# A change to a kernel

A Trainium2 kernel in raw Bass. Each change is traced through the code before it is run; then its result is given, and at the end why.

## The inputs

From the reference program:

~~~python
D_MODEL = 1024
BATCH = 1
SEQ = 512
DEPTH = 1
GRID_W = 64
CTX_LEN = 256
D_MIX = D_MODEL
RET_DIM = 64
RET_WIDTH = D_MIX // 2
RET_HEADS = RET_WIDTH // RET_DIM
RWKV_DIM = 64
RWKV_WIDTH = D_MIX - RET_WIDTH
RWKV_HEADS = RWKV_WIDTH // RWKV_DIM
DECAY_LORA = 64
ICLR_LORA = 64
GATE_LORA = 128
CHUNK = 128
CONV_W = 3
N_EXPERTS = 16
EC_CAPACITY = 2
D_EXPERT = D_MODEL
ROPE_BASE = 10000.0
NORM_EPS = 1e-6
RWKV_GN_EPS = 64e-5
RET_COLS = 5 * RET_WIDTH
RWKV_SPLITS = (RWKV_WIDTH, RWKV_WIDTH, RWKV_WIDTH, DECAY_LORA, DECAY_LORA, ICLR_LORA, GATE_LORA, GATE_LORA)
RWKV_COLS = sum(RWKV_SPLITS)
D_IN = RET_COLS + RWKV_COLS
DEPTH_2 = 2
N_MIXERS = 3
HEAD_DIM = 64
EPS = 1e-6
NEG_INF = -1e30
A_HEADS = D_MODEL // HEAD_DIM
A_WINDOWS = (128, 512, 2048)
A_DILATIONS = (1, 4, 16)
A_GROUPS = len(A_WINDOWS)
ROPE_THETA = 500000.0
ROPE_DIMS = HEAD_DIM // 4
B_CONV_WIDTH = 3
C_Q_HEADS = D_MODEL // HEAD_DIM
C_KV_HEADS = 4
C_THETA = 10000.0
Q_BLOCK = 128
D_FF = 4 * D_MODEL
def setup_inputs(seed=0):
    out = dict(first_inputs(seed))
    for name, value in second_inputs(seed + 1).items():
        if name != "x":
            out[name + "_2"] = value
    return out
def setup_inputs(seed=0):
    import zlib
    import numpy as np
    out = dict(_drawn_inputs(seed))
    spreads = {}
    factors = {'rwkv_lnx_b': 8.0,
     'norm1_2': 2.787,
     'a_q_gain_2': 8.0,
     'a_k_gain_2': 8.0,
     'norm2_2': 3.792}
    for name, (base, spread) in spreads.items():
        noise = np.random.default_rng([zlib.crc32(name.encode()), seed]).standard_normal(out[name].shape)
        drawn = base * np.exp(spread * noise) if base else spread * noise
        out[name] = __import__('jax').numpy.asarray(drawn.astype(out[name].dtype))
    for name, factor in factors.items():
        out[name] = (out[name] * factor).astype(out[name].dtype)
    return out
~~~

## The kernel

This version passes the check below. Parts that the changes do not touch are left out, as marked.

~~~python
from contextlib import ExitStack
import numpy as np
import concourse.bass as bass
from concourse import mybir
F32 = mybir.dt.float32
F32R = mybir.dt.float32r
U32 = mybir.dt.uint32
ALU = mybir.AluOpType
ACT = mybir.ActivationFunctionType
AX = mybir.AxisListType.X
P = 128
D = 1024
KD = D // P
T = 512
TC = 256
TA = T + TC
NT = T // P
NTC = TC // P
HD = 64
CH = 64
# ... lines 21 to 26 left out
RW_W = 512
# ... lines 28 to 33 left out
PW = 256
ROWS = 2
WIDE = 512
HK = KD // 2
HALO = 64
DECAY = float(np.exp(-0.5))
class Buffers:
    pass
class Tally:
    def __init__(self, sem):
        self.sem, self.n = sem, 0
# ... lines 45 to 53 left out
class Stream:
    def __init__(self, nc, slots, lo, hi, full, used, hi_ready, lo_ready):
        self.nc, self.slots, self.lo, self.hi = nc, slots, lo, hi
        self.full, self.used, self.hi_ready, self.lo_ready = full, used, hi_ready, lo_ready
        self.panels, self.landed, self.shape, self.order, self.split = [], [], [], [], []
        self.slot, self.before = [], []
# ... lines 60 to 64 left out
        first = len(self.panels)
# ... lines 66 to 83 left out
    def add(self, *pieces, split=True, row=PW, n_slot=SLOTS):
        self.place(pieces, (pieces[0][0].shape[0] // P, row, sum(src.shape[1] for src, _ in pieces)), split, n_slot)
# ... lines 86 to 88 left out
    def add_matrix(self, w, rows, c0, c1, split=True, n_slot=SLOTS):
        for c in range(c0, c1, PW):
            self.add((w[rows:rows + D, c:min(c + PW, c1)], 0), split=split, n_slot=n_slot)
    def add_wide(self, w, rows, c0, c1):
        for c in range(c0, c1, WIDE):
            for r in range(rows, rows + D, D // 2):
                self.add((w[r:r + D // 2, c:c + WIDE], 0), row=WIDE)
    def view(self, buf, p, used=False):
        k, row, w = self.shape[p]
        v = buf[:, 0:k * row].rearrange("p (k n) -> p k n", k=k)
        return v[:, :, 0:w] if used else v
    def load_until(self, sp, n):
        while self.loaded < len(self.panels) and self.before[self.loaded] < n and self.slot[self.loaded] < self.usable:
            p, s = self.loaded, self.slot[self.loaded]
            if self.before[p] >= 0:
                sp.wait_ge(self.used, self.before[p] + 1)
            for src, c in self.panels[p]:
                if c is None:
                    sp.dma_start(self.slots[s], src).then_inc(self.full[s], 16)
                    continue
                w = src.shape[1]
                sp.dma_start(self.view(self.slots[s], p)[:, :, c:c + w],
                             src.rearrange("(k p) n -> p k n", p=P)).then_inc(self.full[s], 16)
            self.loaded += 1
    def round_until(self, act, n):
        while self.rounded < len(self.split) and self.split[self.rounded] < n:
            q = self.rounded
            p = self.split[q]
            act.wait_ge(self.full[self.slot[p]], self.landed[p])
            if q >= 2:
                act.wait_ge(self.used, self.split[q - 2] + 1)
            self.nc.scalar.copy(self.view(self.hi[:, q % 2], p, True),
                                self.view(self.slots[self.slot[p]], p, True)).then_inc(self.hi_ready, 1)
            self.rounded += 1
    def reduce_until(self, pool, n):
        while self.reduced < len(self.split) and self.split[self.reduced] < n:
            q = self.reduced
            p = self.split[q]
            s = self.slot[p]
            pool.wait_ge(self.hi_ready, q + 1)
            self.nc.gpsimd.tensor_tensor(self.view(self.lo[:, s], p, True), self.view(self.slots[s], p, True),
                                         self.view(self.hi[:, q % 2], p, True).bitcast(F32), ALU.subtract).then_inc(self.lo_ready, 1)
            self.reduced += 1
# ... lines 132 to 136 left out
    def take_split(self, pe):
        p = self.taken
        q = self.order[p]
        pe.wait_ge(self.lo_ready, q + 1)
        self.taken += 1
        return self.view(self.hi[:, q % 2], p), self.view(self.lo[:, self.slot[p]], p)
# ... lines 143 to 147 left out
def dense_half(nc, dst, left, right, r):
    for a, b in ((0, 0), (0, 1), (1, 0)):
        for k in range(HK):
            last = nc.tensor.matmul(dst, left(a, HK * r + k), right(b, k), start=(r + a + b + k == 0),
                                    stop=(r == 1 and a == 1 and k == HK - 1))
    return last
def consts():
# ... lines 155 to 159 left out
    row, column = i[:, None] % CH, i[None, 0:CH]
    low = [np.zeros((P, 2, CH), f) for _ in range(9)]
# ... lines 162 to 213 left out
def param_rows(a):
    rows = [[("c", 8, a["c"]), ("c_ctx", 8, a["c_ctx"]), ("b_mod", 48, a["b_mod"]), ("gains", 32, a["norm_gains"])],
# ... lines 216 to 235 left out
def front(nc, g, a, h_all, h_hi, h_lo):
    sem, st = g.sem, g.stream
    p0, n_panel = st.taken, 2 * D // PW
# ... lines 239 to 243 left out
    copied = sem("params_copied")
# ... lines 245 to 256 left out
    rounded = sem("pre_mix_rounded")
    step = Tally(sem("front_steps"))
    rows = param_rows(a)
# ... lines 260 to 277 left out
        part = [tmp.enter_context(nc.psum_tensor(f"mod_part{i}", [66, P], F32)) for i in range(2)]
        mod_acc = [tmp.enter_context(nc.psum_tensor(f"mod_acc{i}", [P, n_panel, 2], F32)) for i in range(2)]
        acc = [tmp.enter_context(nc.psum_tensor(f"pre_mix_t{i}", [P, T], F32)) for i in range(3)]
# ... lines 281 to 411 left out
class TokenNorm:
    def __init__(self, nc, g, tmp, name, x, banks, gain, permuted, out=None, shift=None, hi=None, lo=None, xn=None, junk=None):
        sb = lambda n, s: tmp.enter_context(nc.sbuf_tensor(name + n, s, F32))
        self.nc, self.g, self.x, self.banks, self.gain, self.shift = nc, g, x, banks, gain, shift
        self.out, self.hi, self.lo = out, hi, lo
# ... lines 417 to 423 left out
        self.rounded = g.sem(name + "_rounded")
# ... lines 425 to 473 left out
class PostNorm:
    def __init__(self, nc, g, tmp, name, col, y, row, banks):
        sb = lambda n, s: tmp.enter_context(nc.sbuf_tensor(name + n, s, F32))
        self.nc, self.g, self.col, self.y, self.row, self.banks = nc, g, col, y, row, banks
        self.diag_ready = g.sem(name + "_diag_ready")
        self.spread = g.sem(name + "_spread")
        self.copied = g.sem(name + "_row_copied")
        self.squared = g.sem(name + "_squares")
        self.taken = g.sem(name + "_taken")
# ... lines 483 to 489 left out
    def spread_out(self, dve):
        self.nc.vector.tensor_tensor(self.diag[:], self.g.ident[:].unsqueeze(1).to_broadcast([P, KD, P]),
                                     self.col.unsqueeze(2).to_broadcast([P, KD, P]), ALU.mult).then_inc(self.diag_ready, 1)
    def rows(self, pe):
        pe.wait_ge(self.diag_ready, 1)
        for h in range(2):
            last = self.nc.tensor.matmul(self.banks[h], self.g.ones[:], self.diag[:, 4 * h:4 * h + 4].rearrange("p k c -> p (k c)"),
                                         start=True, stop=True)
        last.then_inc(self.spread, 1)
# ... lines 499 to 524 left out
    def add(self, dve, j, x, x_ready):
        c = self.rs[:, j:j + 1]
        dve.wait_ge(self.rooted, j + 1)
        self.step.link(dve, self.nc.vector.reciprocal(c, self.rt[:, j:j + 1]))
        dve.wait_ge(self.taken, self.ahead(j, 1) + 1)
        halves = x[:, j].rearrange("p (c t) -> p c t", c=2)
        self.nc.vector.scalar_tensor_tensor(halves, self.y[:, j], c, halves, ALU.mult, ALU.add).then_inc(x_ready, 1)
def retention_inputs(nc, g, hT, q_tok, k_tok, v_tok, gates, rope, loads):
    sem, st = g.sem, g.stream
    p0 = st.taken
    n_panel = RET_COLS // PW
# ... lines 536 to 540 left out
    with ExitStack() as tmp, nc.Block() as block:
        acc = [tmp.enter_context(nc.psum_tensor(f"ret_in{i}", [P, 512], F32)) for i in range(8)]
        prod = [tmp.enter_context(nc.sbuf_tensor(f"ret_rope{i}", [P, NT, RET_H, 32], F32)) for i in range(2)]
        parts = [(q_tok, NT), (k_tok, NTC + NT), (v_tok, NTC + NT)]
# ... lines 545 to 613 left out
    sem = g.sem
# ... lines 615 to 623 left out
        acc = [tmp.enter_context(nc.psum_tensor(f"ret_t{i}", [P, 4, P], F32)) for i in range(2)]
# ... lines 625 to 686 left out
    sem = g.sem
# ... lines 688 to 815 left out
def conv(nc, dve, step, g, idx, out, parts, n=P):
# ... lines 817 to 828 left out
def rwkv_project(nc, g, hT, low, rkv, loads, prep_of):
    sem, st = g.sem, g.stream
    p0 = st.taken
# ... lines 832 to 837 left out
    banks = [(5, 0, 1, 2), (3, 4, 5, 0), (1, 2, 3, 4), (5, 0, 1, 2)]
    convolved = [(0, 6, 12, 12), (15, 18, 30, 30), (30, 33, 45, 45), (45, 48, 60, 60)]
    with ExitStack() as tmp, nc.Block() as block:
        acc = [tmp.enter_context(nc.psum_tensor(f"rw_in{i}", [P, T], F32)) for i in range(6)]
        prep_banks = [tmp.enter_context(nc.psum_tensor(f"rw0_p{i}", [P, T], F32)) for i in range(2)]
# ... lines 843 to 889 left out
        def _(dve):
# ... lines 891 to 896 left out
            def pair(hp):
                v, kv, k, r = (acc[i] for i in banks[hp])
                dve.wait_ge(keyed, hp + 1)
                conv(nc, dve, step, g, 4 + hp, rkv[hp].k, [(k[:], TC, T), (kv[:, 0:TC], 0, TC)])
                conv(nc, dve, step, g, 8 + hp, rkv[hp].v, [(v[:], TC, T), (kv[:, TC:T], 0, TC)])
                dve.wait_ge(st.used, p0 + 2 * hp + 4)
                conv(nc, dve, step, g, hp, rkv[hp].r, [(r[:], 0, T)])
# ... lines 904 to 945 left out
class RwkvPrep:
    def __init__(self, nc, g, hp, f, low, par, restart, temps, banks):
        nm = f"rw{hp}_"
        self.nc, self.g, self.hp, self.f, self.low, self.par, self.restart = nc, g, hp, f, low, par, restart
        self.banks = banks
# ... lines 951 to 1045 left out
    def accumulate(self, dve, d):
# ... lines 1047 to 1056 left out
        V.tensor_tensor(e2, e0, sg, ALU.subtract).then_inc(self.exps_in, 1)
# ... lines 1058 to 1069 left out
    def keep_bonus(self, dve):
        dve.wait_ge(self.sums_done, 2)
        self.nc.vector.tensor_tensor(self.f.bonus, self.banks[0][0][:], self.f.v[:, self.lat], ALU.mult).then_inc(self.bonus_kept, 1)
# ... lines 1073 to 1088 left out
class RwkvOut:
    def __init__(self, nc, g, hp, f, low, par, latT, banks):
        nm = f"rwo{hp}_"
        self.nc, self.g, self.hp, self.f, self.low, self.par, self.latT, self.banks = nc, g, hp, f, low, par, latT, banks
# ... lines 1093 to 1097 left out
        self.square_summed = g.sem(nm + "square_sums")
# ... lines 1099 to 1105 left out
    def load(self, sp):
        sp.dma_start(self.f.g2, self.par.g2_rows[:, :, self.hp * P:(self.hp + 1) * P]).then_inc(self.g2_loaded, 16)
# ... lines 1108 to 1112 left out
    def square_sums(self, pe):
        for d in range(2):
            pe.wait_ge(self.squared, d + 1)
            self.nc.tensor.matmul(self.banks[1][d][:], self.g.headsum[:], self.sq[:, d], start=True, stop=True).then_inc(self.square_summed, 1)
    def gates(self, pe):
        pe.wait_ge(self.g2_loaded, 16)
        for d in range(2):
            if self.shared:
                pe.wait_ge(self.vared, d + 1)
            self.nc.tensor.matmul(self.banks[2][d][:], self.f.g2[:, d], self.low.gl[:, d], start=True, stop=True).then_inc(self.gated, 1)
# ... lines 1123 to 1159 left out
class ModPanels:
    def __init__(self, nc, g, hp, rows, part, banks):
        nm = f"rwm{hp}_"
        self.nc, self.g, self.hp, self.rows = nc, g, hp, rows
        self.n_panel = D // PW
        self.p0 = g.stream.taken
# ... lines 1166 to 1169 left out
        self.part = part[0:98, 0:self.n_panel * HD].rearrange("r (n c) -> r n c", n=self.n_panel)
# ... lines 1171 to 1181 left out
    def keep(self, act):
        act.wait_ge(self.g.stream.used, self.p0 + self.n_panel)
# ... lines 1184 to 1192 left out
    def add(self, dve):
        V, g, hp, step = self.nc.vector, self.g, self.hp, self.step
        dve.wait_ge(self.turned, 1)
        c0 = (2 + hp) * KD
        for ins in mod_add(self.nc, g, c0, self.turn):
            step.mark(ins)
        step.settle(dve)
        gains = lambda i: g.cols[:, g.col["gains"] + i * KD:g.col["gains"] + (i + 1) * KD]
        if hp == 2:
            step.link(dve, V.tensor_scalar(g.ffn_scale[:], g.mod[:, c0:c0 + KD, :], 1.0, None, ALU.add))
# ... lines 1203 to 1209 stand in the diff
    LV = 5
    pe_done = [sem(nm + f"pe_jobs{d}") for d in range(2)]
    dve_done = [sem(nm + f"dve_jobs{d}") for d in range(2)]
    act_done = [sem(nm + f"act_jobs{d}") for d in range(2)]
# ... lines 1214 to 1219 stand in the diff
    states = [f"S{n}" for n in range(1, NB - 1)]
    pe_jobs = ["SB", "SM", "SK", "SR", "KT", "M0", "BT", "AKV", "T1", "M1", "N1", "T2", "M2", "N2", "T3", "M3", "N3", "T4", "AT", "N4",
               "XA", "XV", "ZA", "ZV", "YA", "YV", "G", "H", "RP"] + states + ["Y"]
    dve_jobs = ["SB", "SM", "SK", "SR", "M1", "N1", "M2", "N2", "M3", "N3", "N4", "XV", "ZV", "YA", "YV", "G", "H", "RP"] + ["S0"] + states
    act_jobs = ["KT", "M0", "BT", "AKV", "T1", "T2", "T3", "T4", "AT", "XA", "ZA", "Y"]
    with ExitStack() as tmp, nc.Block() as block:
        b_ = lambda n, s=NB: [tmp.enter_context(nc.sbuf_tensor(f"{nm}{n}{d}", [P, s, CH], F32)) for d in range(2)]
# ... lines 1227 to 1233 stand in the diff
            x = spare[:, at:at + slots * CH].rearrange("p (s t) -> p s t", t=CH)
            at += slots * CH
            return x
        both = [carve(2 * NB).rearrange("p (s h) t -> p s h t", h=2) for _ in range(2)]
        M, MT = ([both[d][:, :, i] for d in range(2)] for i in range(2))
# ... lines 1239 to 1241 left out
        XA, XV = AT, E0
        At, GT, H, Rp, S = M, both, AK, WV, E1
        E = [E0, E1]
        bank = [tmp.enter_context(nc.psum_tensor(f"{nm}q{r}", [P, 2, T], F32)) for r in range(3)]
        prep_banks = [tmp.enter_context(nc.psum_tensor(f"{nm}p{b}", [P, T], F32)) for b in range(2)]
        prep = prep_of([prep_banks] * 4) if prep_of else None
        out = out_of([prep_banks] * 3) if out_of else None
        st, p0 = g.stream, g.stream.taken
# ... lines 1250 to 1252 left out
        mods = ModPanels(nc, g, hp, Kt[0][0:66].rearrange("r s t -> r (s t)")[:, 0:T].rearrange("r (n c) -> r n c", c=P), bank[region["S1", 1]][:, 1], prep_banks)
# ... lines 1254 to 1256 left out
        part = lambda d, name, n=NB // 2: bank[region[name, d]][:, :, 0:n * CH].rearrange("p b (s t) -> p b s t", t=CH)
# ... lines 1258 to 1285 left out
        def _(pe):
            mm = nc.tensor.matmul
            dve = lambda d, job: pe.wait_ge(dve_done[d], dve_jobs.index(job) + 1)
            act = lambda d, job: pe.wait_ge(act_done[d], act_jobs.index(job) + 1)
# ... lines 1290 to 1475 left out
        def _(dve):
# ... lines 1477 to 1479 left out
            def run(name, d):
                own = lambda job: dve.wait_ge(dve_done[d], dve_jobs.index(job) + 1)
# ... lines 1482 to 1497 left out
                elif name[0] in "MN":
                    lv = int(name[1])
                    buf = M if name[0] == "M" else MT
# ... lines 1501 to 1504 left out
                elif name in ("YA", "YV"):
                    own("XV")
                    buf = XA if name == "YA" else XV
# ... lines 1508 to 1552 left out
        def _(act):
# ... lines 1554 to 1568 left out
            nc.scalar.copy(two_banks(Vt[:]), part(0, "V")).then_inc(v_turned, 1)
            for job in act_jobs[1:]:
                for d in range(2):
                    run(job, d)
                if prep and job == "M0":
                    prep.sigmoid(act, 1)
                elif prep and job == "BT":
                    prep.sigmoid(act, 2)
                elif prep and job == "T1":
# ... lines 1578 to 1583 stand in the diff
                    out.squares(act)
                    out.root(act)
                if job == "ZA":
                    for d in range(2):
                        for h, after in ((0, "XA"), (1, "YV")):
                            act.wait_ge(pe_done[d], pe_jobs.index(after) + 1)
                            zero = g.ident[head(1 - h), chunk(h)].unsqueeze(1).to_broadcast([HD, NB, CH])
                            nc.scalar.copy(GT[d][head(1 - h), :, h], zero).then_inc(zeroed, 1)
                    mods.keep(act)
        @block.gpsimd
        def _(pool):
            for lv in range(1, LV + 1):
                for d in range(2):
# ... lines 1597 to 1599 left out
                        pool.wait_ge(pe_done[d], pe_jobs.index(f"T{lv - 2}") + 1)
                    nc.gpsimd.tensor_tensor(E[lv % 2][d][:], AT[d][:], tri[:, 2 + lv, d].unsqueeze(1).to_broadcast([P, NB, CH]),
                                            ALU.mult).then_inc(pool_done[d], 1)
# ... lines 1603 to 1636 stand in the diff
            out.variance(dve)
            for i in range(7):
                out.finish(dve, i)
def project_rows(nc, g, name, part, x, norm_of, x_after=None, xn=None, junk=None, begun=None):
    st = g.stream
    first = 1 if begun else 0
    p0 = st.taken - first
    n_panel = 2 * D // WIDE
    filled = g.sem(name + "_filled")
    added = g.sem(name + "_first_half_added")
    with ExitStack() as tmp, nc.Block() as block:
        acc = list(begun or [])
        acc += [tmp.enter_context(nc.psum_tensor(f"{name}_o{i}", [P, WIDE], F32)) for i in range(len(acc), 2 * NT)]
        acc = [b if len(b.shape) == 2 else b[:].rearrange("p j t -> p (j t)") for b in acc]
# ... lines 1651 to 1680 left out
        def _(dve):
# ... lines 1682 to 1696 left out
                if c == 0:
                    last.then_inc(added, 1)
            norm.mean(dve, NT - 1)
# ... lines 1700 to 1708 stand in the diff
    reduced = g.sem(name + "_reduced")
    x_loaded = g.sem(name + "_x_loaded")
# ... lines 1711 to 1719 stand in the diff
            for dst, src in x_loads:
                sp.dma_start(dst, src).then_inc(x_loaded, 16)
            for dst, src in loads:
                sp.dma_start(dst, src).then_inc(tables_loaded, 16)
            st.load_until(sp, p0 + n_panel)
# ... lines 1725 to 1750 stand in the diff
                for j in range(NT):
# ... lines 1752 to 1758 stand in the diff
                        if j:
                            norm.root(act, j - 1)
                        norm.square(act, j)
            norm.root(act, NT - 1)
        @block.gpsimd
        def _(pool):
# ... lines 1765 to 1774 stand in the diff
                    if c:
                        post.mean(dve, j)
                    post.take(dve, j, c, acc[NT * c + j][:])
                    if c:
                        if j:
                            norm.mean(dve, j - 1)
                        if j == 0:
                            dve.wait_ge(x_loaded, 16 * len(x_loads))
# ... lines 1783 to 1789 left out
def router(nc, g, h2T, w_r, pick, tokrow, tokcol, xsT, selT, h2, sel):
    sem = g.sem
# ... lines 1792 to 1809 left out
    with ExitStack() as tmp, nc.Block() as block:
        sb = lambda n, s, dt=F32: tmp.enter_context(nc.sbuf_tensor("router_" + n, s, dt))
# ... lines 1812 to 1814 left out
        rows = sb("logit_rows", [E_N, T])
# ... lines 1816 to 1819 left out
        bank = [tmp.enter_context(nc.psum_tensor(f"router_b{i}", [P, 512], F32)) for i in range(8)]
# ... lines 1821 to 1872 left out
        def _(act):
            def round_tokens(i):
                act.wait_ge(tok_turned, i + 1)
                nc.scalar.copy(by_row(h2[0], i), from_turn(i)).then_inc(tok_rounded, 1)
# ... lines 1877 to 1882 left out
            for k in range(KD):
                act.wait_ge(gathered, k + 1)
                nc.scalar.copy(xsT[:, k, 0:512], bank[4 + k % 4][:]).then_inc(stored, 1)
        @block.vector
        def _(dve):
            V = nc.vector
            spread_out = lambda x: x.unsqueeze(2).to_broadcast([P, NT, E_N])
            def reduce_tokens(i):
                dve.wait_ge(tok_rounded, i + 1)
                V.tensor_tensor(by_row(h2[1], i), from_turn(i), by_row(h2[0], i).bitcast(F32), ALU.subtract).then_inc(tok_ready, 1)
# ... lines 1893 to 1895 left out
            V.tensor_copy(rows[:], turn[0:E_N, :]).then_inc(logits_kept, 1)
            dve.wait_ge(logits_turned, 1)
            step.link(dve, V.tensor_reduce(red[:, 0], half(logit), AX, ALU.max))
            V.tensor_tensor(aff[:], half(logit), spread_out(red[:, 0]), ALU.subtract).then_inc(maxed, 1)
# ... lines 1900 to 1902 left out
            V.tensor_tensor(aff[:], aff[:], spread_out(red[:, 1]), ALU.mult).then_inc(aff_ready, 1)
# ... lines 1904 to 1945 left out
    for first, units in ((0, (("down", 2), ("gate_up", 8), ("gate_up", 9), ("down", 3))),
                         (2, (("gate_up", 10), ("gate_up", 11), ("down", 4), ("gate_up", 12))),
                         (4, (("gate_up", 14), ("gate_up", 15), ("down", 6), ("down", 7)))):
# ... lines 1949 to 1951 left out
def experts(nc, g, xsT, ye, selT, h2, sel):
    sem, st = g.sem, g.stream
    p0 = st.taken
# ... lines 1955 to 1957 left out
    copied = sem("moe_gate_up_copied")
# ... lines 1959 to 1966 left out
    with ExitStack() as tmp, nc.Block() as block:
# ... lines 1968 to 1970 left out
        acc = [[tmp.enter_context(nc.psum_tensor(f"moe_gu{i}{h}", [P, 512], F32)) for h in range(2)] for i in range(2)]
# ... lines 1972 to 1984 left out
        def _(pe):
            last_turned = -1
            def early(t, i):
                if i >= len(steps[t]):
                    return
                first, n = steps[t][i]
# ... lines 1991 to 2110 left out
def scatter(nc, g, xsT, ye, selT, x, post_of, norm_of):
    st = g.stream
    summed = g.sem("moe_summed")
    with ExitStack() as tmp, nc.Block() as block:
        acc = [tmp.enter_context(nc.psum_tensor(f"moe_s{i}", [P, 512], F32)) for i in range(4)]
        banks = [tmp.enter_context(nc.psum_tensor(f"moe_n{i}", [P, 512], F32))[:] for i in range(4)]
        norm = norm_of(tmp, banks)
        post = post_of(tmp, banks[0:2])
        post.ahead = lambda j, c: 2 * j + c
# ... lines 2120 to 2171 left out
PER_GROUP = 6 * NT
# ... lines 2173 to 2184 left out
def dilated(nc, g, f, groups, acc, spill, tables, restore, moves, num, md, o_tok, o_hi, o_lo):
    sem, st = g.sem, g.stream
    p0 = st.taken
# ... lines 2188 to 2201 left out
    copied = sem("a_turned_copied")
# ... lines 2203 to 2219 left out
        n, hp, i, s = units[u]
        return range(2 * i, 2 * i + 2) if is_near(n) else range(NT)
    with ExitStack() as tmp, nc.Block() as block:
# ... lines 2223 to 2230 left out
        low, den = md[:, :, :, 0], md[:, :, :, 1]
# ... lines 2232 to 2252 left out
        def _(pe):
# ... lines 2254 to 2294 left out
            def score(u):
# ... lines 2296 to 2301 left out
                for i, j in enumerate(tiles(u)):
                    first = j * P if near else HALO + j * P
# ... lines 2304 to 2382 left out
        def _(act):
# ... lines 2384 to 2424 left out
            def copy(u, e):
                n = 2 * u + e
                act.wait_ge(turned, n + 1)
                if n >= 2:
                    act.wait_ge(applied, n - 1)
                nc.scalar.copy(f.pT[e][:], tp[:]).then_inc(copied, 1)
# ... lines 2431 to 2474 left out
        def _(dve):
# ... lines 2476 to 2507 left out
            def scale(i, h=slice(0, GH)):
# ... lines 2509 to 2519 left out
                if n_head == GH:
                    rows = x.rearrange("p j (h d) -> p (j h) d", d=HD)
# ... lines 2522 to 2664 left out
def norm_slots(i):
    first = PER_GROUP * (i // 2) + 8 * (i % 2 + 1)
# ... lines 2667 to 2677 left out
def mlp(nc, g, nm, yT, x, norm_of=None, store=None):
    sem, st = g.sem, g.stream
    p0 = st.taken
# ... lines 2681 to 2684 left out
    rounded = sem(nm + "_rounded")
# ... lines 2686 to 2688 left out
    with ExitStack() as tmp, nc.Block() as block:
# ... lines 2690 to 2694 left out
        acc = [tmp.enter_context(nc.psum_tensor(f"{nm}_o{i}", [P, WIDE], F32)) for i in range(NT)]
# ... lines 2696 to 2734 left out
        def _(act):
            st.round_until(act, p0 + 2)
            for t, (kind, q, n) in enumerate(order):
# ... lines 2738 to 2740 left out
                if kind == 1:
# ... lines 2742 to 2747 left out
                    nc.scalar.copy(hid_hi[:, q % 2, c], hid[:, q % 2, c]).then_inc(rounded, 1)
# ... lines 2749 to 2758 left out
        def _(dve):
            V = nc.vector
            for t, (kind, q, n) in enumerate(order):
                i = NP * q + n
                if kind == 1:
# ... lines 2764 to 2769 left out
                    dve.wait_ge(rounded, i + 1)
                    V.tensor_tensor(hid_parts[1][:, q % 2, c], hid[:, q % 2, c], hid_hi[:, q % 2, c].bitcast(F32), ALU.subtract).then_inc(hidden, 1)
# ... lines 2772 to 2795 left out
def gated_conv(nc, g, yT, z_hi, z_lo):
    sem, st = g.sem, g.stream
    p0 = st.taken
    emptied = sem("gc_emptied")
    copied = sem("gc_b_c_copied")
    rounded = sem("gc_rounded")
    step = Tally(sem("gc_steps"))
    n_chunk = D // PW
    with ExitStack() as tmp, nc.Block() as block:
# ... lines 2805 to 2808 left out
        acc = [[tmp.enter_context(nc.psum_tensor(f"gc_o{s}{i}", [P, T], F32)) for i in range(2)] for s in range(3)]
# ... lines 2810 to 2813 left out
        def _(pe):
            for n in range(3 * n_chunk):
                c, part = n // 3, n % 3
                w = st.take_split(pe)
                if c:
                    if part < 2:
                        pe.wait_ge(copied, 2 * (c - 1) + part + 1)
# ... lines 2821 to 2829 left out
        def _(act):
            def split(c):
                act.wait_ge(emptied, c + 1)
                nc.scalar.copy(z_hi[:, 2 * c:2 * c + 2], z[:, c % 2]).then_inc(rounded, 1)
            st.round_until(act, p0 + 2)
            for c in range(n_chunk):
                for part in range(2):
# ... lines 2837 to 2842 left out
                    last.then_inc(copied, 1)
# ... lines 2844 to 2848 left out
        def _(dve):
            V = nc.vector
            tap = lambda t, k: g.cols[:, g.col["b_conv"] + KD * t + k:g.col["b_conv"] + KD * t + k + 1]
            def lower(c):
                dve.wait_ge(rounded, c + 1)
                V.tensor_tensor(z_lo[:, 2 * c:2 * c + 2], z[:, c % 2], z_hi[:, 2 * c:2 * c + 2].bitcast(F32), ALU.subtract)
            for c in range(n_chunk):
# ... lines 2856 to 2858 left out
                dve.wait_ge(copied, 2 * c + 2)
# ... lines 2860 to 2878 left out
def program(nc, a, out):
    with ExitStack() as ctx:
        g = Buffers()
        g.sb = lambda n, s, dt=F32: ctx.enter_context(nc.sbuf_tensor(n, s, dt))
        g.sb_in = lambda stack, n, s, dt=F32: stack.enter_context(nc.sbuf_tensor(n, s, dt))
        g.passing = []
        def sem(name):
            g.passing.append(nc.alloc_semaphore(name=name))
            return g.passing[-1]
# ... lines 2888 to 2891 left out
        def twin(name, shape, dtype, side="left"):
            size = 4 * int(np.prod(shape[1:]))
            return nc.alloc_sbuf_tensor_at(name, shape, dtype, offset=nc.sbuf_base - size if side == "left" else nc.sbuf_top)
        g.twin = twin
        g.sem = sem
# ... lines 2897 to 2904 left out
        g.post = g.sb("post_gains", [P, 2, KD])
# ... lines 2906 to 2913 left out
        g.weight_spare = g.twin("weight_hi_spare", [P, 2 * KD * PW], F32)
# ... lines 2915 to 2918 left out
        st.add_wide(w, 0, 0, 3 * RET_W)
# ... lines 2920 to 2923 left out
        for hp in range(4):
            st.add((w[:, r0 + 1024 + hp * P:r0 + 1024 + (hp + 1) * P], 0), n_slot=3)
# ... lines 2926 to 2932 stand in the diff
                st.add_rows(a["w_gate"][e], i)
                st.add_rows(a["w_up"][e], i)
# ... lines 2935 to 2962 left out
        with ExitStack() as first:
            latT = g.sb_in(first, "latT", [P, KD, T])
            lat_lo = g.twin("latT_lo", [P, KD, T], F32R)
            with ExitStack() as mix:
# ... lines 2967 to 2971 left out
                with ExitStack() as ret:
# ... lines 2973 to 2989 left out
                        retention_states(nc, g, q_tok, k_tok, v_tok, qT, kT, states, fade, hop)
                    retention(nc, g, qT, kT, v_tok, gates, states, near, reach, latT)
# ... lines 2992 to 3008 stand in the diff
                    f.A, f.Bh, f.Kh, f.Y = A, Bh, Kh, Y
                    f.pc, f.pm, f.pn, f.pe, f.carry = small[hp % 2]
                    f.r, f.k, f.v = rkv[hp].r, rkv[hp].k, rkv[hp].v[:]
                    f.g2 = rkv[hp].rk[:, 2 * T:2 * T + 2 * P].rearrange("p (d c) -> p d c", d=2)
                    if hp == 0:
                        f.R, f.bonus, f.less, f.terms = R[:], bonus[:], Kh[:, 0], Bh[:, 0, 0:T]
# ... lines 3015 to 3022 left out
                rwkv_project(nc, g, hT, low, rkv, [(tri[:], a["c_tri"]), (par.w2[:], a["rwkv_w2"]), (par.a2[0:64, :], a["rwkv_a2"]),
                                                   (restart[:], a["c_restart"])],
                             lambda banks: RwkvPrep(nc, g, 0, fs[0], low, par, restart, temps, banks))
            par.g2_rows = a["rwkv_g2"].rearrange("d p n -> p d n")
            temps = in_rows(g.ring[:, 2:SLOTS].rearrange("p s n -> p (s n)"), 8)
            for hp in range(4):
# ... lines 3029 to 3038 stand in the diff
            x_spare = g.twin("x_spare", [P, 2, NT, D // 2], F32)
            lat_hi = g.sb_in(first, "latT_hi", [P, KD, T], F32R)
            lat_spare = g.twin("latT_hi_spare", [P, KD, T], F32)
            halves = lambda x: [x[:, 4 * i:4 * i + 4, :].rearrange("p k t -> p (k t)") for i in range(2)]
            st.slots[SLOTS:] = [g.weight_spare[:, i * KD * PW:(i + 1) * KD * PW] for i in range(2)] + halves(latT) + halves(lat_spare)
            by_token = lambda x: x.rearrange("(p j) d -> p j d", j=NT)
            with ExitStack() as moe:
                xsT = g.sb_in(moe, "moe_xsT", [P, KD, E_N * CAP])
                selT = g.sb_in(moe, "moe_selT", [P, E_N // 2, T])
                with ExitStack() as tmp:
                    right = lambda n, shape: tmp.enter_context(nc.sbuf_tensor(n, shape, F32, side="right"))
                    w_r = right("w_router", [P, KD, E_N])
                    pick = right("pick", [E_N, E_N, P])
                    tokrow = right("tokrow", [P, T])
                    tokcol = right("tokcol", [P, NT])
                    h2T = latT
                    with ExitStack() as head:
                        mix = xsT[:, 0:NT].rearrange("p j (c t) -> p j c t", c=2)
                        row = g.sb_in(head, "post_mix_row", [P, D])
                        pre_ffn = lambda t, banks: TokenNorm(nc, g, t, "pre_ffn", x, banks, lambda k: g.ffn_scale[:, k, 0:1], False, out=h2T,
                                                             shift=lambda k: g.mod[:, 3 * KD + k, 0:1])
# ... lines 3060 to 3066 stand in the diff
                    ye.append(g.sb_in(moe, "moe_ye1", [P, E_N // 4, D]))
                    sel = g.twin("router_sel", [P, NT, E_N * CAP], F32R)
                    router(nc, g, h2T, w_r, pick, tokrow, tokcol, xsT, selT, h2, sel)
                experts(nc, g, xsT, ye, selT, h2, sel)
                row = g.sb_in(moe, "post_ffn_row", [P, D])
                def normed(name, gain, layer, permuted):
                    c0 = g.col[gain] + KD * layer
                    return lambda t, banks, **spare: TokenNorm(nc, g, t, name, x, banks, lambda k: g.cols[:, c0 + k:c0 + k + 1], permuted,
                                                               hi=lat_hi, lo=lat_lo, **spare)
# ... lines 3076 to 3082 left out
            with ExitStack() as att:
# ... lines 3084 to 3111 left out
                for j, lo, hi, first in ((0, 0, HALO, T - HALO), (0, HALO, P, 0), (1, 0, P, HALO), (2, 0, P, HALO + P), (3, 0, P, HALO + 2 * P)):
                    rows = slice(first // NT, (first + hi - lo) // NT)
# ... lines 3114 to 3123 left out
                banks = [att.enter_context(nc.psum_tensor(f"a_o{i}", [P, NT, P], F32)) for i in range(NT)]
# ... lines 3125 to 3166 left out
~~~

## The check

Each version is built for the chip and then run in the instruction-level simulator with its race detector on. The run must end, and the outputs must be finite and agree with the reference within bounds. A version can fail by a data race, a semaphore race, a deadlock, NaN or inf, wrong values, a read of memory that it has not written, or a refusal by the build. The simulator fills memory that was never written with NaN and refuses most reads of bytes that still belong to an earlier tile.

## Change 1, to the kernel above

~~~diff
--- before.py
+++ after.py
@@ -1203,7 +1203,7 @@
             step.mark(V.tensor_tensor(g.ffn_scale[:], g.ffn_scale[:], gains(2).unsqueeze(2).to_broadcast([P, KD, 2]), ALU.mult))
         elif hp in (0, 3):
             step.mark(V.tensor_tensor(g.post[:, hp // 3], g.mod[:, c0:c0 + KD, 0], gains(1 + 2 * (hp // 3)), ALU.mult))
-def rwkv_scan(nc, g, hp, f, tri, prep_of, out_of):
+def rwkv_scan(nc, g, hp, f, tri, prep_of, out_of, spare, mixed):
     sem = g.sem
     nm = f"rws{hp}_"
     NB, NL = TA // CH, T // CH
@@ -1214,6 +1214,7 @@
     pool_done = [sem(nm + f"masks{d}") for d in range(2)]
     v_placed = sem(nm + "v_placed")
     v_turned = sem(nm + "v_turned")
+    mixed_rounded = sem(nm + "mixed_rounded")
     zeroed = sem(nm + "other_heads_zeroed")
     step = Tally(sem(nm + "steps"))
     order = [list(range(NB)), list(range(NBC - 1, -1, -1)) + list(range(NB - 1, NBC - 1, -1))]
@@ -1227,7 +1228,6 @@
         AT, AK, E1, E0, WV, Kt = (b_(n) for n in ("AT", "AK", "E1", "E0", "WV", "Kt"))
         RB = b_("RB", NL)
         Vt = tmp.enter_context(nc.sbuf_tensor(nm + "Vt", [P, NB, CH], F32))
-        spare = g.weight_spare[:]
         at = 0
         def carve(slots):
             nonlocal at
@@ -1578,6 +1578,11 @@
                     prep.root(act)
                 elif prep and job == "T2":
                     prep.exps(act, 0)
+                elif mixed and job == "T2":
+                    st.round_until(act, p0 + mods.n_panel + 1)
+                    x, hi, lo = mixed
+                    for k in range(HK):
+                        nc.scalar.copy(hi[:, k], x[:, k]).then_inc(mixed_rounded, 1)
                 elif prep and job == "AT":
                     prep.exps(act, 1)
                 if out and job == "ZA":
@@ -1603,34 +1608,48 @@
                 if prep and lv == 4:
                     pool.wait_ge(pe_done[0], pe_jobs.index("KT") + 1)
                     prep.scale_keys(pool, 0)
+            if mixed:
+                st.reduce_until(pool, p0 + mods.n_panel + 1)
+                x, hi, lo = mixed
+                for k in range(HK):
+                    pool.wait_ge(mixed_rounded, k + 1)
+                    nc.gpsimd.tensor_tensor(lo[:, k], x[:, k], hi[:, k].bitcast(F32), ALU.subtract)
             if prep:
                 pool.wait_ge(pe_done[0], pe_jobs.index("AT") + 1)
                 prep.scale_normed(pool, 0)
                 pool.wait_ge(pe_done[1], pe_jobs.index("AT") + 1)
                 prep.scale_keys(pool, 1)
                 prep.scale_normed(pool, 1)
-def rwkv_out(nc, g, hp, f, low, par, latT):
+def rwkv_out(nc, g, hp, f, low, par, latT, part, begun):
     st = g.stream
+    p0 = st.taken
     with ExitStack() as tmp, nc.Block() as block:
-        acc = [tmp.enter_context(nc.psum_tensor(f"rwo{hp}_p{i}", [P, T], F32)) for i in range(6)]
-        out = RwkvOut(nc, g, hp, f, low, par, latT, [acc[2 * i:2 * i + 2] for i in range(3)])
+        acc = [tmp.enter_context(nc.psum_tensor(f"rwo{hp}_p{i}", [P, T], F32)) for i in range(4)]
+        out = RwkvOut(nc, g, hp, f, low, par, latT, [acc[0:2], acc[2:4], acc[0:2]])
         @block.sync
         def _(sp):
             out.load(sp)
-            st.load_until(sp, st.taken)
+            st.load_until(sp, p0 + 1)
         @block.gpsimd
         def _(pool):
-            st.reduce_until(pool, st.taken + 2)
+            st.reduce_until(pool, p0 + 2)
         @block.tensor
         def _(pe):
+            def tile(j):
+                return dense_half(nc, begun[j][:], lambda a, k: part(a, k)[:, j * P:(j + 1) * P], lambda b, k: w[b][:, k, :], 0)
             out.sums(pe)
+            w = st.take_split(pe)
+            tile(0)
+            out.square_sums(pe)
+            tile(1)
             out.gates(pe)
-            out.square_sums(pe)
+            tile(2)
+            tile(3).then_inc(st.used, 1)
         @block.scalar
         def _(act):
             out.squares(act)
+            st.round_until(act, p0 + 2)
             out.root(act)
-            st.round_until(act, st.taken + 2)
         @block.vector
         def _(dve):
             out.centre(dve)
@@ -1700,9 +1719,9 @@
             norm.scale(dve, NT - 1)
             for k in range(KD):
                 norm.lower(dve, k)
-def project_mixed(nc, g, name, xT, hi, lo, x, x_loads, loads, post_of, norm_of):
+def project_mixed(nc, g, name, xT, hi, lo, x, x_loads, loads, post_of, norm_of, begun):
     st = g.stream
-    p0 = st.taken
+    p0 = st.taken - 1
     n_panel = 2 * D // WIDE
     filled = g.sem(name + "_filled")
     rounded = g.sem(name + "_rounded")
@@ -1711,9 +1730,9 @@
     tables_loaded = g.sem(name + "_tables_loaded")
     parts = (hi, lo)
     with ExitStack() as tmp, nc.Block() as block:
-        acc = [tmp.enter_context(nc.psum_tensor(f"{name}_o{i}", [P, WIDE], F32)) for i in range(2 * NT)]
+        acc = begun + [tmp.enter_context(nc.psum_tensor(f"{name}_o{i}", [P, WIDE], F32)) for i in range(NT, 2 * NT)]
         norm = norm_of(tmp, [b[:] for b in acc[0:4]])
-        post = post_of(tmp, [b[:] for b in acc[4:6]])
+        post = post_of(tmp, [b[:] for b in acc[6:8]])
         post.ahead = lambda j, c: NT * c + j
         @block.sync
         def _(sp):
@@ -1725,26 +1744,25 @@
             sp.wait_ge(tables_loaded, 16 * len(loads))
         @block.tensor
         def _(pe):
-            for n in range(n_panel):
+            for n in range(1, n_panel):
                 w = st.take_split(pe)
-                if n < 2:
-                    pe.wait_ge(reduced, HK * (n + 1))
-                elif n == 2:
-                    pe.wait_ge(post.copied, 1)
+                if n == 2:
+                    pe.wait_ge(reduced, HK)
                 for j in range(NT):
-                    last = dense_half(nc, acc[NT * (n // 2) + j][:], lambda a, k: parts[a][:, k, j * P:(j + 1) * P],
-                                      lambda b, k: w[b][:, k, :], n % 2)
-                    if n % 2 and j + 1 < NT:
+                    if n == 1 and j == 1:
+                        post.rows(pe)
+                    elif n == 1 and j == 2:
+                        pe.wait_ge(post.copied, 1)
+                    last = dense_half(nc, acc[NT * (n % 2) + j][:], lambda a, k: parts[a][:, k, j * P:(j + 1) * P],
+                                      lambda b, k: w[b][:, k, :], n // 2)
+                    if n >= 2 and j + 1 < NT:
                         last.then_inc(filled, 1)
                 last.then_inc(st.used, 1)
-                if n == 0:
-                    post.rows(pe)
             pe.wait_ge(post.taken, NT)
             norm.turn(pe)
         @block.scalar
         def _(act):
-            st.round_until(act, p0 + 1)
-            for k in range(KD):
+            for k in range(HK, KD):
                 nc.scalar.copy(hi[:, k], xT[:, k]).then_inc(rounded, 1)
             st.round_until(act, p0 + n_panel)
             for c in range(2):
@@ -1752,7 +1770,7 @@
                     if j + 1 < NT:
                         act.wait_ge(filled, (NT - 1) * c + j + 1)
                     else:
-                        act.wait_ge(st.used, p0 + 2 * c + 2)
+                        act.wait_ge(st.used, p0 + 3 + c)
                     post.square(act, j, c, acc[NT * c + j][:])
                     if c:
                         post.root(act, j)
@@ -1765,10 +1783,10 @@
             st.reduce_until(pool, p0 + n_panel)
         @block.vector
         def _(dve):
-            for k in range(KD):
-                dve.wait_ge(rounded, k + 1)
+            post.spread_out(dve)
+            for k in range(HK, KD):
+                dve.wait_ge(rounded, k - HK + 1)
                 nc.vector.tensor_tensor(lo[:, k], xT[:, k], hi[:, k].bitcast(F32), ALU.subtract).then_inc(reduced, 1)
-            post.spread_out(dve)
             post.copy_rows(dve)
             for c in range(2):
                 for j in range(NT):
@@ -2926,7 +2944,9 @@
             st.add((w[:, r0 + hp * P:r0 + (hp + 1) * P], 0), (w[:, r0 + 512 + hp * P:r0 + 512 + (hp + 1) * P], P), n_slot=3)
         st.add_matrix(a["w_mod"], 0, 2 * D, 6 * D - D // 2, split=False, n_slot=2)
         st.add_matrix(a["w_mod"], 0, 6 * D - D // 2, 6 * D, split=False)
-        st.add_wide(a["w_out"], 0, 0, D)
+        for r in range(0, D, D // 2):
+            for c in range(0, D, WIDE):
+                st.add((a["w_out"][r:r + D // 2, c:c + WIDE], 0), row=WIDE)
         st.add_slots([None] * 4, [lasting(f"slot{s}_full") for s in range(SLOTS, SLOTS + 4)])
         def add_gate_up(e):
             for i in range(KD // ROWS):
@@ -2992,17 +3012,22 @@
                 retire()
                 rw = first.enter_context(ExitStack())
                 buf = lambda stack, n, shape: g.sb_in(stack, "rw_" + n, [P] + shape)
-                low, par, f = Buffers(), Buffers(), Buffers()
-                low.wl, low.al, low.gl = buf(rw, "wl", [TA]), buf(rw, "al", [TA]), buf(rw, "gl", [2, T])
-                par.w2, par.a2 = buf(rw, "w2", [RW_W]), buf(rw, "a2", [RW_W])
-                tri = buf(rw, "tri", [9, 2, CH])
-                restart = buf(rw, "restart", [TA])
+                low, par = Buffers(), Buffers()
                 rkv = [Buffers() for _ in range(4)]
-                for hp in range(4):
+                def pair(hp):
                     rkv[hp].rk, rkv[hp].v = buf(rw, f"rk{hp}", [T + TA]), buf(rw, f"v{hp}", [TA])
                     rkv[hp].r, rkv[hp].k = rkv[hp].rk[:, 0:T], rkv[hp].rk[:, T:T + TA]
+                low.gl, Y = buf(rw, "gl", [2, T]), buf(rw, "Y", [2, T])
+                pair(3)
+                low.wl, low.al, par.w2 = buf(rw, "wl", [TA]), buf(rw, "al", [TA]), buf(rw, "w2", [RW_W])
+                ret_hi = g.twin("latT_hi_ret", [P, HK, T], F32R)
+                R, bonus, par.a2 = buf(rw, "R", [2, T]), buf(rw, "bonus", [T]), buf(rw, "a2", [RW_W])
+                pair(0)
+                last_spare = g.twin("rw_last_spare", [P, 2 * KD * PW], F32)
+                pair(1)
+                pair(2)
+                tri, restart = buf(rw, "tri", [9, 2, CH]), buf(rw, "restart", [TA])
                 A, Bh, Kh = (buf(rw, n, [2, TA]) for n in ("A", "Bh", "Kh"))
-                R, Y, bonus = buf(rw, "R", [2, T]), buf(rw, "Y", [2, T]), buf(rw, "bonus", [T])
                 small = [[buf(rw, f"{n}{i}", [2, TA // CH]) for n in ("pc", "pm", "pn", "pe", "carry")] for i in range(2)]
                 fs = [Buffers() for _ in range(4)]
                 for hp, f in enumerate(fs):
@@ -3029,10 +3054,13 @@
                 prep_of = lambda banks: RwkvPrep(nc, g, hp + 1, fs[hp + 1], low, par, restart, temps, banks)
                 out_of = lambda banks: RwkvOut(nc, g, hp - 1, fs[hp - 1], low, par, latT, banks)
                 st.usable = 2 if hp < 3 else SLOTS
-                rwkv_scan(nc, g, hp, fs[hp], tri, prep_of if hp < 3 else None, out_of if hp else None)
+                rwkv_scan(nc, g, hp, fs[hp], tri, prep_of if hp < 3 else None, out_of if hp else None,
+                          g.weight_spare[:] if hp < 3 else last_spare[:], (latT, ret_hi, lat_lo) if hp == 3 else None)
                 if hp % 2:
                     retire()
-            rwkv_out(nc, g, 3, fs[3], low, par, latT)
+            mixing = first.enter_context(ExitStack())
+            banks = [mixing.enter_context(nc.psum_tensor(f"w_out_o{i}", [P, WIDE], F32)) for i in range(NT)]
+            rwkv_out(nc, g, 3, fs[3], low, par, latT, lambda i, k: (ret_hi, lat_lo)[i][:, k], banks)
             retire()
             rw.close()
             x = g.sb_in(first, "x", [P, NT, D])
@@ -3060,7 +3088,8 @@
                         post_mix = lambda t, banks: PostNorm(nc, g, t, "post_mix", g.post[:, 0], mix, row, banks)
                         project_mixed(nc, g, "w_out", latT[:], lat_hi[:], lat_lo[:], x, [(x[:], by_token(a["x"]))],
                                       [(w_r[:], a["w_router"].rearrange("(k p) e -> p k e", p=P)), (pick[:], a["c_pick"]),
-                                       (tokrow[:], a["c_tokrow"]), (tokcol[:], a["c_tokcol"])], post_mix, pre_ffn)
+                                       (tokrow[:], a["c_tokrow"]), (tokcol[:], a["c_tokcol"])], post_mix, pre_ffn, banks)
+                    mixing.close()
                     retire()
                     ye = [g.sb_in(moe, "moe_ye0", [P, E_N // 4, D])]
                     h2 = [lat_hi[:].rearrange("p (j c) t -> p j (c t)", j=NT), g.twin("router_h2_lo", [P, NT, D], F32R)]
~~~

### Trace

1. Hunks in order.
 - `rwkv_scan` gains `spare, mixed`, the semaphore `mixed_rounded`, ScalarE rounding at job T2, and Pool work after the mask loop (panel remainder, then `lo`).
 - `rwkv_out`: four scratch PSUM banks instead of six, four `begun` banks, one `w_out` panel multiplied, a new PE order.
 - `project_mixed`: starts at n=1; post banks move to `acc[6:8]`; the indices, `filled`, `used` and `reduced` waits change; only k 4..7 are split.
 - `program`: `w_out` panel order becomes r outer, c inner; the `rw` SBUF order changes; twins `latT_hi_ret` and `rw_last_spare` are added; a `mixing` stack holds four PSUM tensors.

2. Panel order against indices. The new panels are (r0,c0), (r0,c1), (r1,c0), (r1,c1). `rwkv_out` takes panel 0 with r=0 into `begun[0..3]`. Then `acc[NT * (n % 2) + j]` with `n // 2` gives n=1: banks 4..7, r=0; n=2: banks 0..3, r=1; n=3: banks 4..7, r=1. Columns and halves agree.

3. PSUM accumulation. `start=(r + a + b + k == 0)` is true once per bank: in `tile(j)` for banks 0..3, and at n=1 for banks 4..7. At n=2 banks 0..3 receive matmuls with no start. Does anything between clear their bits? `rwkv_out` scratch is four other banks, and `project_mixed` allocates only four more while `mixing` holds the first four. Each tensor is 512 fp32, one bank, so both blocks use 8. The Trainium skill (PSUM page) says that the bits persist and only TensorE changes them. Closed.

4. `post.rows` now writes `acc[6]` and `acc[7]` at n=1, j=1. PE then fills `acc[5]`, and before `acc[6]` (j=2) executes `pe.wait_ge(post.copied, 1)`. VectorE copies the rows from 6 and 7 while PE is in 5, so no bank collides. Could it deadlock? `rows` waits `diag_ready`, and `post.spread_out(dve)` is now VectorE's first instruction. `copy_rows` follows four lowers, each waiting `rounded` at k-HK+1 = 1..4; ScalarE makes those four copies before any other wait. No cycle.

5. Counts in `project_mixed`. p0 = taken-1. `used` is p0+1 on entry, from `tile(3).then_inc(st.used, 1)`; it becomes p0+2, p0+3, p0+4 after n=1,2,3. `act.wait_ge(st.used, p0 + 3 + c)` therefore matches n=2 for c=0 and n=3 for c=1. `filled` rises 3 times at n=2 and 3 at n=3; waits are 1..3 and 4..6. `reduced` reaches 4 and `pe.wait_ge(reduced, HK)` precedes the first read of k 4..7. Rounding the panel at p0+2 needs `used` p0+1; the one at p0+3 needs p0+2, reached after n=1, which depends only on steps 4's chain. Closed.

6. Address of `ret_hi`. Let B be the base of `rw`. gl 4096 and Y 4096 give 8192; pair(3) is 5120+3072, reaching 16384; wl 3072, al 3072, w2 2048 reach 24576. The twin of HK*T*4 = 8192 bytes is B+16384..B+24576. Later `x` takes B..B+16384 after `rw.close()` and `latT_hi` takes B+16384..B+32768. Its first half k 0..3 is exactly `ret_hi`. So n=1 reads, through `hi[:, 0..3]`, bytes written by the four T2 copies. Is the changed name a fault? Both are raw allocations at one address, same F32R type, and no printed instruction writes between. The x DMA ends at B+16384; ScalarE's own copies begin at B+24576. The bytes are right.

7. What `ret_hi` overwrites. wl, al and w2 are inputs of the prep, and scan 3 has `prep_of if hp < 3 else None`. The printed `RwkvOut` lines use `low.gl` and `par.g2_rows`, neither in the range. Closed for the printed readers.

8. `last_spare`. R 4096, bonus 2048, a2 2048 reach B+32768, pair(0) reaches B+40960; the 16384-byte twin covers B+24576..B+40960. In scan 3 it holds M, MT and GT, among others: `carve(2 * NB)` twice is 48 slots of 256 bytes, 12288 for these, and the capacity equals that of the old spare. Readers in scan 3 could be `fs[3]` and, through `out_of`, `fs[2]`. Their r, k, v and g2 are in pairs 3 and 2, outside the range. `f.R` and `f.bonus` of `fs[3]` and `fs[2]` are assigned in lines left out; if either used pair 0 or the first buffers, values would be lost. No printed line does so. The move itself is needed: the twin named `weight_hi_spare` points to the rounding buffers, which `round_until` now fills in scan 3.

9. In-place lower. `lat_lo` is the twin of the 16384 bytes of `latT`. Pool computes `lo[:, k]` from `x[:, k]` over the same bytes, after `pool.wait_ge(mixed_rounded, k + 1)`; counts 1..4 match four copies. Nothing reads raw retention rows afterwards: `project_mixed` copies only `range(HK, KD)`. The operands are all SBUF, legal for Pool, and shapes are [P,512] each. The remaining half, k 4..7, is written by the rwkv outputs as rows of the other heads, which the T2 copies do not touch. The Pool subtractions carry no increment; their PE reader is in the next `nc.Block()`, so they rest on the block boundary, as `lower` in `gated_conv` shows the same form. How the boundary drains is not printed.

10. T2 rounding and deadlock. `round_until(act, p0 + mods.n_panel + 1)` covers panel p0+4, `w_out` 0, since the mod panels are `split=False`. ScalarE waits for its DMA. If its slot predecessor were a mod panel consumed only after T2, a cycle would arise. The placement and the scan's sync code are left out. The last two mod panels use the full ring and `st.usable = SLOTS` in scan 3, so an idle slot for `w_out` 0 is consistent but not shown. Pool's `reduce_until` waits only `hi_ready`, after masks whose jobs do not need `lo`.

11. `rwkv_out` order. Banks 0 and 2 of `RwkvOut` are both `acc[0:2]`. Does `gates` overwrite sums still being read? PE first issues `square_sums`, whose `pe.wait_ge(self.squared, d + 1)` reaches 2 only after ScalarE squared the centred rows, hence after `centre` read the sums. If `shared` is true the extra `vared` wait is also reachable, because `square_sums` has already been issued. ScalarE rounds panel p0+1 between squares and root; it waits a DMA and an old `used` value, not PE's later work. `w` is assigned before `tile(0)`. Pool reduces the same panel. Closed.

12. Scopes. `mixing` holds only PSUM, so `rw.close()` frees SBUF undisturbed; it closes after `project_mixed`. SBUF total of `rw` is unchanged. One semaphore per scan is added and `retire()` follows odd pairs; small growth.

13. Weighing. No printed fault is found. The riskiest new access is PE at n=1 reading `latT_hi` k 0..3 as written through `latT_hi_ret`, closed by the byte sum 16384..24576 and the block order. What stays open is the unseen placement of `R` and `bonus` for later pairs (wrong values) and the slot of `w_out` 0 (deadlock). The forecast is that the version passes.

Verdict before the run: it passes the check (chance of passing: 77 in 100).

### Result

The version read memory that it had not written, or went out of bounds.

~~~text
RuntimeError: Attempt to read data for sbuf tensor latT_hi (id: 157) accessed memory that's potentially conflicting with
  - latT_hi_ret_1782 (line 2912, 
~~~

## Trying a fix

The message, cut after line 2912, says that a read through `latT_hi` (id 157) meets bytes held by `latT_hi_ret_1782`; 2912 is the `return` line of `twin`. The address sum of step 6 is right: HK*T*4 = 8192 bytes from B+16384 hold k 0..3. But scan 3 writes them through `ret_hi`, and `project_mixed` now copies only `range(HK, KD)` through `hi`. At n=1, `n // 2` is 0, so PE reads k 0..3 through `latT_hi`, which never wrote them. Skipping n=0 and copies 0..3 set this off. The repair must read k 0..3 through `latT_hi_ret` and k 4..7 through `latT_hi`. Copying the bytes again would undo the early split. `rwkv_out` already reads through `ret_hi`; `lo` is `lat_lo` in both blocks, so neither needs mending.

~~~diff
--- before.py
+++ after.py
@@ -1720,5 +1720,5 @@
             for k in range(KD):
                 norm.lower(dve, k)
-def project_mixed(nc, g, name, xT, hi, lo, x, x_loads, loads, post_of, norm_of, begun):
+def project_mixed(nc, g, name, xT, hi, lo, x, x_loads, loads, post_of, norm_of, begun, early_hi):
     st = g.stream
     p0 = st.taken - 1
@@ -1729,5 +1729,5 @@
     x_loaded = g.sem(name + "_x_loaded")
     tables_loaded = g.sem(name + "_tables_loaded")
-    parts = (hi, lo)
+    part = lambda a, k: (early_hi if k < HK else hi, lo)[a][:, k]
     with ExitStack() as tmp, nc.Block() as block:
         acc = begun + [tmp.enter_context(nc.psum_tensor(f"{name}_o{i}", [P, WIDE], F32)) for i in range(NT, 2 * NT)]
@@ -1754,5 +1754,5 @@
                     elif n == 1 and j == 2:
                         pe.wait_ge(post.copied, 1)
-                    last = dense_half(nc, acc[NT * (n % 2) + j][:], lambda a, k: parts[a][:, k, j * P:(j + 1) * P],
+                    last = dense_half(nc, acc[NT * (n % 2) + j][:], lambda a, k: part(a, k)[:, j * P:(j + 1) * P],
                                       lambda b, k: w[b][:, k, :], n // 2)
                     if n >= 2 and j + 1 < NT:
@@ -3089,5 +3089,5 @@
                         project_mixed(nc, g, "w_out", latT[:], lat_hi[:], lat_lo[:], x, [(x[:], by_token(a["x"]))],
                                       [(w_r[:], a["w_router"].rearrange("(k p) e -> p k e", p=P)), (pick[:], a["c_pick"]),
-                                       (tokrow[:], a["c_tokrow"]), (tokcol[:], a["c_tokcol"])], post_mix, pre_ffn, banks)
+                                       (tokrow[:], a["c_tokrow"]), (tokcol[:], a["c_tokcol"])], post_mix, pre_ffn, banks, ret_hi)
                     mixing.close()
                     retire()
~~~

At n=1 the high operand is read under the name that wrote it; n=2 and n=3 read k 4..7 under `latT_hi`, whose four copies write them. Addresses, counts, arithmetic and SBUF totals stay. The run got through scan 3 far enough to reach this read, which favours the slot order and weakens the deadlock doubt. Wrong values from the moved buffers, or a race after this point, could still have been hidden, but the printed waits argue against both. Chance of passing: 85 in 100.

The patched version passed the check.

The run confirms that the naming fault was the only one the check met (the patched version was not run on a chip). By the printed layout, addresses, data and waits are unchanged, so the patch only quiets the check and gives up no part of the change. "Copying the bytes again would undo the early split" is too strong: `rwkv_out` would still use it. Such copies would have to take k 0..3 from `ret_hi`, because the in-place lower has already overwritten those rows of `latT`. Of the two omissions that were said to set the fault off, only that of copies 0..3 did: n=0 would have read the same bytes through `latT_hi`.

## Why change 1 failed

The rule, stated in the check, is that most reads of bytes that still belong to an earlier tile are refused; it held here even though both names start at one address. Before the change `project_mixed` wrote all of `hi` with `for k in range(KD)`, so the reader's own name had claimed every byte. By the printed layout a chip would read the intended values, since an operand there is a start address and steps (the Trainium skill, SBUF page): the checker alone objects (not run on a chip).

The trace in hindsight. Step 6 went wrong. It asked "Is the changed name a fault?" and closed with "raw allocations at one address, same F32R type", as if equal address and type settled ownership. The check "refuses most reads of bytes that still belong to an earlier tile", and the printed `hi[:, k]` copies start at `HK`. That pair of lines showed the failure before the run.

Step 13 then named this very read as the riskiest access and called it closed by the byte sum, which proves the overlap that the checker refuses. `rwkv_out` in the same change reads through `(ret_hi, lat_lo)[i][:, k]`, the form that the patched version gives to n=1. Step 9, on the in-place lower, and step 8, on `last_spare`, met no objection in its run.

To carry over. When a change moves the write of a buffer to an alias at the same address, list the name of the last writer and of each reader for every index range; under this checker matching bytes do not make a read through the other name legal.
